# A change to a kernel

A Trainium2 kernel in Tile. Each change is traced through the code before it is run; then its result is given, and at the end why.

## The inputs

From the reference program:

~~~python
D_MODEL = 1024
BATCH = 1
SEQ = 2048
DEPTH = 1
N_MIXERS = 3
HEAD_DIM = 64
N_HEADS = D_MODEL // HEAD_DIM
REL_BUCKETS = 32
REL_MAX_DIST = 2048
Q_BLOCK = 128
LN_EPS = 1e-5
GLA_HEADS = 4
GLA_DK = D_MODEL // 2 // GLA_HEADS
GLA_DV = D_MODEL // GLA_HEADS
GLA_GATE_RANK = 16
GLA_TAU = 16.0
GLA_CHUNK = 64
GLA_IN = 2 * GLA_HEADS * GLA_DK + 2 * GLA_HEADS * GLA_DV + GLA_GATE_RANK
NSA_KV_GROUPS = 4
NSA_Q_PER_KV = N_HEADS // NSA_KV_GROUPS
CMP_LEN = 32
CMP_STRIDE = 16
CMP_HIDDEN = 256
SEL_LEN = 64
SEL_TOP = 16
WIN_LEN = 512
NSA_IN = N_HEADS * HEAD_DIM + 6 * NSA_KV_GROUPS * HEAD_DIM + 3 * N_HEADS
DIL_GROUPS = ((128, 1), (512, 4), (2048, 16))
DIL_IN = len(DIL_GROUPS) * 3 * N_HEADS * HEAD_DIM
D_FF = 2816
CONV_W = 3
DN_ALPHA = (2 * DEPTH) ** 0.25
DN_BETA = (8 * DEPTH) ** -0.25
kernel_name = "hybrid_gla_nsa_dilated_deepnorm"
_drawn_inputs = setup_inputs
def setup_inputs(seed: int = 0) -> dict:
    key = jax.random.key(seed)
    keys = iter(jax.random.split(key, 32))
    def nrm(shape, std):
        return std * jax.random.normal(next(keys), shape, jnp.float32)
    n_a, n_b, n_c = (len(range(m, DEPTH, N_MIXERS)) for m in range(N_MIXERS))
    D = D_MODEL
    hd = N_HEADS * HEAD_DIM
    return {
        'x': nrm((BATCH, SEQ, D), 1.0),
        'c': nrm((BATCH, D), 1.0),
        'rel_table': nrm((REL_BUCKETS, N_HEADS), 0.5),
        'mod_w': nrm((DEPTH, 2, D, 3 * D), 0.5 * D ** -0.5),
        'mod_b': nrm((DEPTH, 2, 3 * D), 0.02),
        'ln_g': 1.0 + nrm((DEPTH, 2, D), 0.02),
        'ln_b': nrm((DEPTH, 2, D), 0.02),
        'gla_w_in': nrm((n_a, D, GLA_IN), D ** -0.5),
        'gla_w_a2': nrm((n_a, GLA_GATE_RANK, GLA_HEADS * GLA_DK), GLA_GATE_RANK ** -0.5),
        'gla_b_a': nrm((n_a, GLA_HEADS * GLA_DK), 0.1),
        'gla_norm_g': 1.0 + nrm((n_a, GLA_DV), 0.02),
        'gla_w_o': nrm((n_a, GLA_HEADS * GLA_DV, D), DN_BETA * (GLA_HEADS * GLA_DV) ** -0.5),
        'nsa_w_in': nrm((n_b, D, NSA_IN), D ** -0.5),
        'nsa_cmp_pe': nrm((n_b, 2, CMP_LEN, HEAD_DIM), 0.1),
        'nsa_cmp_w1': nrm((n_b, 2, CMP_LEN * HEAD_DIM, CMP_HIDDEN), (CMP_LEN * HEAD_DIM) ** -0.5),
        'nsa_cmp_b1': nrm((n_b, 2, CMP_HIDDEN), 0.02),
        'nsa_cmp_w2': nrm((n_b, 2, CMP_HIDDEN, HEAD_DIM), CMP_HIDDEN ** -0.5),
        'nsa_w_o': nrm((n_b, hd, D), DN_BETA * hd ** -0.5),
        'dil_w_in': nrm((n_c, D, DIL_IN), D ** -0.5),
        'dil_w_o': nrm((n_c, hd, D), DN_BETA * hd ** -0.5),
        'ffn_w_up': nrm((DEPTH, D, 2 * D_FF), D ** -0.5),
        'ffn_conv_w': nrm((DEPTH, CONV_W, D_FF), CONV_W ** -0.5),
        'ffn_conv_b': nrm((DEPTH, D_FF), 0.02),
        'ffn_w_down': nrm((DEPTH, D_FF, D), DN_BETA * D_FF ** -0.5),
    }
def setup_inputs(seed=0):
    import zlib
    import numpy as np
    out = dict(_drawn_inputs(seed))
    spreads = {}
    factors = {'gla_b_a': 3.161, 'gla_norm_g': 21.464, 'ffn_conv_b': 8.0}
    for name, (base, spread) in spreads.items():
        noise = np.random.default_rng([zlib.crc32(name.encode()), seed]).standard_normal(out[name].shape)
        drawn = base * np.exp(spread * noise) if base else spread * noise
        out[name] = __import__('jax').numpy.asarray(drawn.astype(out[name].dtype))
    for name, factor in factors.items():
        out[name] = (out[name] * factor).astype(out[name].dtype)
    return out
~~~

## The kernel

This version passes the check below. Parts that the changes do not touch are left out, as marked.

~~~python
from contextlib import ExitStack
import concourse.bass as bass
import concourse.tile as tile
from concourse import mybir
from concourse.masks import make_identity
from concourse._compat import with_exitstack
F32 = mybir.dt.float32
F32R = mybir.dt.float32r
U32 = mybir.dt.uint32
AF = mybir.ActivationFunctionType
ALU = mybir.AluOpType
PSUM = bass.MemoryType.PSUM
DRAM = bass.MemoryType.DRAM
P = 128
D = 1024
S = 2048
KT = D // P
NH = 4
DV = 256
TB = 512
NTB = S // TB
CH = 64
DFF = 2816
NJ = DFF // P
# ... lines 25 to 31 left out
def kernel_body(
    ctx: ExitStack,
# ... lines 34 to 48 left out
    wup: bass.AP,
    cw: bass.AP,
    cb: bass.AP,
    wdn: bass.AP,
    out: bass.AP,
):
    nc = tc.nc
# ... lines 56 to 65 stand in the diff
        tc.add_manual_dep(later.ins, earlier.ins.name,
                          mybir.DependencyInfo(mybir.DependencyClass.NoSync, mybir.DependencyReason.DATA),
                          reason="issue order")
    def load_later(dst, src):
        order(load(dst, src), stream_loads[-1])
    def psum(tag, bufs=1):
# ... lines 72 to 77 stand in the diff
        if "last" in accs:
            order(nc.scalar.copy(h, src), accs["last"])
        else:
            nc.scalar.copy(h, src)
        return nc.vector.tensor_tensor(l, src if lsrc is None else lsrc, h.bitcast(F32), op=ALU.subtract)
    def mm3(po, a, b, first, last, resumed=False):
        nc.tensor.matmul(po, a[0], b[0], start=first, stop=False, skip_group_check=resumed)
        nc.tensor.matmul(po, a[0], b[1], start=False, stop=False, skip_group_check=resumed)
        nc.tensor.matmul(po, a[1], b[0], start=False, stop=last, skip_group_check=resumed)
# ... lines 87 to 93 left out
    def load_unit():
        raw = raw_tile()
        stream_loads.append(load(raw, stream[len(stream_loads)][0]))
        loaded.append(raw)
    def issue(n):
        while len(issued) < min(n, len(stream)):
            if not loaded:
                load_unit()
            raw = loaded.pop(0)
# ... lines 103 to 109 stand in the diff
        n = taken[0]
        taken[0] += 1
        issue(n + 1 + ahead[0])
        return issued[n]
    c_sb = const.tile([P, KT], F32, name="c_sb")
    load(c_sb, cT)
    mbs_sb = const.tile([P, 2, KT, 2], F32, name="mbs_sb")
    load(mbs_sb, mbs)
    cs = const.tile([P, KT], F32, name="cs")
    nc.scalar.activation(cs, c_sb, AF.Silu)
# ... lines 120 to 137 left out
    ba_sb = const.tile([P, NH], F32, name="ba_sb")
    ng_sb = const.tile([P, 2], F32, name="ng_sb")
    cw_sb = const.tile([P, NJ, 3], F32, name="cw_sb")
    cb_sb = const.tile([P, NJ], F32, name="cb_sb")
    halo = const.tile([P, NJ, 2], F32, name="halo")
    A2 = const.tile([P, KT], F32, name="A2")
    B2 = const.tile([P, KT], F32, name="B2")
# ... lines 145 to 150 stand in the diff
        raws = []
        for hf in range(2):
            raws.append(raw_tile("mraw"))
            load(raws[-1], mws[s, kt, hf])
        return raws
    def mod_cols(s, kts, raws=None, pool=True, after=None):
        raws = raws or [mod_load(s, kt) for kt in kts]
        for kt in kts:
            accs[s, kt] = t2p.tile([P, 2, 256], F32, tag="t2", name="macc")
        early, late = (3, 7) if after is None else (1, 3)
        for dk in range(KT):
            sc = cs[:, dk:dk + 1]
            for kt, raw in zip(kts, raws):
                acc = accs[s, kt]
                wk = raw[dk // 4].rearrange("p (k c) -> p k c", k=4)[:, dk % 4]
                if dk == 0:
                    i0 = nc.vector.tensor_scalar(acc[:, 0], wk, sc, None, op0=ALU.mult)
                    if after is not None:
                        order(i0, after)
                elif pool and dk == early:
                    nc.gpsimd.tensor_scalar(acc[:, 1], wk, sc, None, op0=ALU.mult)
                elif pool and dk == late:
                    tmp = smp.tile([P, 256], F32, tag="mtmp", name="mtmp", bufs=1)
                    nc.gpsimd.tensor_scalar(tmp, wk, sc, None, op0=ALU.mult)
                    nc.gpsimd.tensor_tensor(acc[:, 1], acc[:, 1], tmp, op=ALU.add)
                else:
                    accs["last"] = nc.vector.scalar_tensor_tensor(acc[:, 0], wk, sc, acc[:, 0],
                                                                  op0=ALU.mult, op1=ALU.add)
        for kt in kts:
            acc = accs[s, kt]
            if pool:
                (nc.gpsimd if after is None else nc.vector).tensor_tensor(acc[:, 1], acc[:, 0], acc[:, 1], op=ALU.add)
            accs[s, kt] = acc[:, 1 if pool else 0]
    def mod_fin(s, kt):
        acc = accs.pop((s, kt))
        pm = psum("w", 4)
# ... lines 187 to 189 left out
    def gate_step(s, dk, gs):
        if dk == 0:
            gs["acc"] = actp.tile([P, D], F32, tag="act", name="gacc")
        acc = gs["acc"]
        raw = raw_tile("graw")
        load(raw, mwg[s, dk])
        if dk == 0:
            nc.vector.tensor_scalar(acc, raw, cs[:, 0:1], None, op0=ALU.mult)
        else:
            nc.vector.scalar_tensor_tensor(acc, raw, cs[:, dk:dk + 1], acc, op0=ALU.mult, op1=ALU.add)
    def gate_end(s, G, gs):
        load(G, mbg[s:s + 1].partition_broadcast(P))
        for hf in range(2):
            pm = psum("w", 4)
# ... lines 204 to 209 stand in the diff
        steps.setdefault(u, []).append((fn, a))
    def tick():
        u = pos[0]
        pos[0] += 1
        for fn, a in steps.pop(u, []):
# ... lines 215 to 221 stand in the diff
            for pr in range(4):
                raw = raw_tile("xraw")
                load(raw, xT[tb, pr])
                for k in range(2):
                    kt = 2 * pr + k
                    r = raw[:, k * 512:k * 512 + 512]
                    nc.vector.tensor_scalar(r, r, md[:, 0, kt, 1:2], md[:, 0, kt, 0:1], op0=ALU.mult, op1=ALU.add)
                    t = act_tile("xm")
                    split(t[:, 0], t[:, 1], r)
                    xm.append(t)
            return xm
        G1 = ab.tile([P, D], F32, name="G1")
        def fold_G1(half):
            def f(raw):
                rv = raw.rearrange("p (k c) -> p k c", k=2)
                g = G1[:, None, half * 512:half * 512 + 512].to_broadcast([P, 2, 512])
                nc.gpsimd.tensor_tensor(rv, rv, g, op=ALU.mult)
            return f
        start = {}
        def start_loads(pr):
            w = [[actp.tile([P, 1024], F32, tag="act", name="mraw") for hf in range(2)] for i in range(2)]
# ... lines 243 to 249 stand in the diff
            stream.append((wab[n], None if n < 24 else fold_G1((n - 24) // 4)))
        start_loads(0)
        war = t2p.tile([P, KT, 16], F32, tag="t2", name="war")
        load(war, wa)
        for n in range(3):
            load_unit()
# ... lines 256 to 258 left out
        load(ba_sb, ba)
        load(ng_sb, ng)
        waw = ab.tile([P, KT, 96], F32R, name="waw")
        for r in range(3):
            order(nc.scalar.copy(waw[:, :, r * 32:r * 32 + 16], war), acc_last)
            nc.vector.tensor_tensor(waw[:, :, r * 32 + 16:r * 32 + 32], war,
                                    waw[:, :, r * 32:r * 32 + 16].bitcast(F32), op=ALU.subtract)
        w2s = ab.tile([96, 512], F32R, name="w2s")
        def make_w2s():
            w2r = t2p.tile([96, 512], F32, tag="t2", name="w2r")
            load(w2r, wa2)
            order(nc.scalar.copy(w2s, w2r), accs["last"])
            nc.vector.tensor_tensor(w2s[64:96], w2r[64:96], w2s[64:96].bitcast(F32), op=ALU.subtract)
# ... lines 272 to 283 left out
        for tb in range(1, NTB):
# ... lines 285 to 297 left out
                az = t2p.tile([P, TB], F32, tag="t2", name="az")
# ... lines 299 to 301 left out
                mn = t2p.tile([P, TB], F32, tag="t2", name="mn")
# ... lines 303 to 323 left out
            A3 = t2p.tile([96, TB], F32R, tag="t2", name="A3")
# ... lines 325 to 327 left out
        def gemm_a(xm):
            pa = psum("w", 4)
            mm_a(pa, xm, range(KT))
            return evac_a(pa)
        def gemm_start():
            banks = [psum("mm", 4) for _ in range(4)]
            pq, pk, pa = psum("w", 4), psum("w", 4), psum("w", 4)
# ... lines 335 to 394 left out
        def gemm_v(xm, tick):
# ... lines 396 to 401 left out
            tick()
            return v
        def gemm_f(xm):
            w = unit()
            wv = w.rearrange("p s (k c) -> p s k c", k=KT)
            po = psum("mm", 4)
            for kt in range(KT):
                mm3(po, (wv[:, 0, kt], wv[:, 1, kt]), (xm[kt][:, 0], xm[kt][:, 1]), kt == 0, kt == KT - 1)
            return po
        def gemm_q(xm, E, tick, pq=None):
            E1, E2, el = E
            pq = gemm_f(xm) if pq is None else pq
# ... lines 414 to 416 left out
            nc.vector.scalar_tensor_tensor(Q32[:, :, 0:64], qv[:, :, 0], QSCALE, ev[:, :, 0], op0=ALU.mult, op1=ALU.mult)
            nc.vector.scalar_tensor_tensor(Q32[:, :, 128:192], qv[:, :, 1], QSCALE, ev[:, :, 1], op0=ALU.mult, op1=ALU.mult)
            nc.vector.tensor_tensor(Q32[:, :, 64:128], Q32[:, :, 128:192],
                                    el[:, 0, :, None].to_broadcast([P, 4, 64]), op=ALU.mult)
            Q = ab.tile([P, 2, 4, 192], F32R, tag="Q", name="Q", bufs=2)
            split(Q[:, 0], Q[:, 1], Q32)
            tick()
            return Q
        def gemm_k(xm, E, tick, pk=None):
            E1, E2, el = E
# ... lines 427 to 433 stand in the diff
                nc.gpsimd.tensor_tensor(kk[:, :, c], kk[:, :, c],
                                        el[:, 1 + c, :, None].to_broadcast([P, 4, CH]), op=ALU.mult)
            tick()
            return KI, KI32
        def gemm_r(xm, tick):
            pr = gemm_f(xm)
            t = ab.tile([P, TB], F32, tag="sr", name="sr", bufs=4)
            a = nc.scalar.activation(t, pr, AF.Silu)
            order(a, exp_done[-1])
            silu_done.append(a)
            tick()
            return t
        def head_a(H):
# ... lines 447 to 453 stand in the diff
            H["at"] = []
            for g in range(2):
                pa = psum("w", 4)
                pav = pa[:, 0:384].rearrange("p (s c) -> p s c", s=2)
                for i in range(2):
                    s = 2 * g + i
                    tk = slice(s * P, s * P + P)
                    mm3(pav[:, i], (KI[:, 0, tk], KI[:, 1, tk]), (Q[:, 0, s], Q[:, 1, s]), True, True)
# ... lines 462 to 465 left out
                at = ab.tile([P, 2, 2, P], F32R, tag="at", name="at", bufs=2)
                split(at[:, 0], at[:, 1], am)
                H["at"].append(at)
        def head_b(H):
            h, v, KTt, el = H["h"], H["v"], H["KT"], H["el"]
            vs = slice((h % 2) * DV, (h % 2) * DV + DV)
            H["S"] = []
            for g in range(2):
                pst = psum("w", 4)
                for i in range(2):
                    s = 2 * g + i
                    H["S"].append(Shl[h])
                    if H["last"] and s == 3:
                        continue
                    tk = slice(s * P, s * P + P)
                    po = pst[:, i * DV:i * DV + DV]
                    mm3(po, (KTt[:, 0, tk], KTt[:, 1, tk]), (v[s][:, 0, vs], v[s][:, 1, vs]), True, True)
                for i in range(2):
# ... lines 484 to 486 left out
                    po = pst[:, i * DV:i * DV + DV]
                    if H["S"][s] is None:
                        nc.vector.tensor_copy(S32[:, h], po)
                    else:
                        nc.vector.scalar_tensor_tensor(S32[:, h], S32[:, h], el[:, 1, s:s + 1], po,
                                                       op0=ALU.mult, op1=ALU.add)
                    st1 = ab.tile([P, 2, DV], F32R, tag="Shl", name="Shl", bufs=8)
                    split(st1[:, 0], st1[:, 1], S32[:, h])
                    Shl[h] = st1
                    if i == 0:
                        H["S"][-1] = st1
# ... lines 498 to 504 stand in the diff
                at = H["at"][g]
                for i in range(2):
                    s = 2 * g + i
                    pos = po[:, i * DV:i * DV + DV]
                    st = H["S"][s]
                    mm3(pos, (at[:, 0, i], at[:, 1, i]), (v[s][:, 0, vs], v[s][:, 1, vs]), True, st is None)
                    if st is not None:
                        mm3(pos, (Q[:, 0, s, 0:128], Q[:, 1, s, 0:128]), (st[:, 0], st[:, 1]), False, True)
                sq = t2p.tile([P, DV], F32, tag="t2", name="sq")
                for i in range(2):
                    s = 2 * g + i
                    nc.scalar.activation(sq, po[:, i * DV:i * DV + DV], AF.Square, scale=1.0 / 16.0,
                                         accum_out=ss[:, s:s + 1])
                gs = slice(2 * g, 2 * g + 2)
                rsqrt_eps(ss[:, gs], ss[:, gs])
                for i in range(2):
                    s = 2 * g + i
                    nc.scalar.activation(on[:, s], po[:, i * DV:i * DV + DV], AF.Copy, scale=ss[:, s:s + 1])
            H["on"] = on
        def head_d(H):
            on = H["on"]
            for e in range(2):
                pt = psum("w", 4)
                for s in range(4):
                    nc.tensor.transpose(pt[:, s * P:s * P + P], on[:, s, e * P:e * P + P], ident)
                sr = H["sr"][e]
                nc.vector.scalar_tensor_tensor(sr, pt, ng_sb[:, e:e + 1], sr, op0=ALU.mult, op1=ALU.mult)
                gt = act_tile("gated")
                split(gt[:, 0], gt[:, 1], sr)
                H["gated"].append(gt)
# ... lines 535 to 541 stand in the diff
        def out_proj(tb, half, gated, zs, tick):
            cs_ = slice(half * 512, half * 512 + 512)
            banks = [psum("mm", 4) for _ in range(4)]
            for u in range(4):
                w = unit()
                wv = w.rearrange("p s (k c) -> p s k c", k=2)
                for t in range(4):
                    tk = slice(t * P, t * P + P)
# ... lines 550 to 553 left out
                if u < 3:
                    tick()
            for t in range(4):
                nc.vector.scalar_tensor_tensor(zs[t][:, cs_], zs[t][:, cs_], ALPHA, banks[t],
                                               op0=ALU.mult, op1=ALU.add)
                if half == 1:
                    normalise(zs[t])
                    store(zn_d[tb * 4 + t], zs[t])
            tick()
        def ln1_out(tb, zs, kts):
            for kt in kts:
                pt = psum("w", 4)
                for t in range(4):
                    nc.tensor.transpose(pt[:, t * P:t * P + P], zs[t][:, kt * P:kt * P + P], ident)
                xt = t2p.tile([P, TB], F32, tag="t2", name="xt")
                nc.vector.tensor_scalar(xt, pt, A2[:, kt:kt + 1], B2[:, kt:kt + 1], op0=ALU.mult, op1=ALU.add)
                store(xm2_d[tb][kt // 2][:, kt % 2], xt)
        def normalise(z):
            st = smp.tile([P, 2, 6], F32, tag="bst", name="bst")
# ... lines 573 to 588 left out
        def gate2():
            G2t = actp.tile([P, D], F32, tag="act", name="G2t")
            gate_end(1, G2t, gs2)
            store(G2_d, G2t)
            load(cw_sb, cw)
            load(cb_sb, cb)
        for tb in range(NTB):
            last = tb + 1 == NTB
            b = 32 * tb
            gated = []
            Hs = [dict(h=h, last=last, gated=gated) for h in range(NH)]
            for i, u in ((0, 6), (1, 8), (2, 18), (3, 20)):
                at_unit(b + u, head_a, Hs[i])
                at_unit(b + u + 1, head_b, Hs[i])
            for i, u in ((0, 8), (1, 10), (2, 20), (3, 22)):
                at_unit(b + u, head_c, Hs[i])
            for i, u in ((0, 10), (1, 12), (2, 22), (3, 24)):
                at_unit(b + u, head_d, Hs[i])
            if tb == 0:
                load(lnc, lncol)
                for k in range(8):
                    at_unit(5 + k, gate_step, 0, k, gs1)
                at_unit(13, gate_end, 0, G1, gs1)
                for kt in range(KT):
                    at_unit(13 + kt, mod_cols, 1, (kt,))
                    at_unit(14 + kt, mod_fin, 1, kt)
                at_unit(23, mod2)
            if tb == 1:
# ... lines 617 to 622 stand in the diff
                at_unit(b + 29, next_decays)
            pqk = {}
            if tb == 0:
                xm, A3, v0, pqk["pq"], pqk["pk"] = gemm_start()
                nxt["E"] = decays(A3)
            else:
                v0 = gemm_v(xm, tick)
            E = nxt["E"]
            for pr in range(2):
                v = v0 if pr == 0 else gemm_v(xm, tick)
                for h in (2 * pr, 2 * pr + 1):
                    H = Hs[h]
                    H["v"], H["el"] = v, E[h][2]
                    H["Q"] = gemm_q(xm, E[h], tick, pqk.pop("pq", None))
                    H["KI"], H["KK"] = gemm_k(xm, E[h], tick, pqk.pop("pk", None))
                for h in (2 * pr, 2 * pr + 1):
                    Hs[h]["sr"] = []
                    for e in range(2):
                        Hs[h]["sr"].append(gemm_r(xm, tick))
            zs = load_z(tb)
            if not last:
                at_unit(b + 32 + 2, ln1_out, tb, zs, range(0, 4))
                at_unit(b + 32 + 3, ln1_out, tb, zs, range(4, 8))
# ... lines 646 to 652 stand in the diff
        n = len(w)
        for k in range(n):
# ... lines 655 to 784 stand in the diff
            o = hc_d[hf]
            if j % 2 == 0:
                store(o[0][:, m], h0)
                held.append((h0, h1))
                return
            a11, a21 = held.pop()
            a12, a22 = h0, h1
# ... lines 792 to 847 stand in the diff
    def row(i, alpha=False):
        r = dn.tile([P, D], F32, name=f"row{i}")
        load(r, lnrow[i:i + 1].partition_broadcast(P))
# ... lines 851 to 857 stand in the diff
    def d_load():
        p, i, g = groups[len(dloaded)]
        n = min(2, NP - g)
# ... lines 861 to 867 stand in the diff
    def d_split():
# ... lines 869 to 875 stand in the diff
    def d_get(q):
        while len(dloaded) < min(q + 4, len(groups)):
            d_load()
        while len(dready) < min(q + 3, len(groups)):
            d_split()
        return dready[q]
    def init_acc(p, b, t):
# ... lines 883 to 889 stand in the diff
        nc.gpsimd.tensor_tensor(sm[:, 2:3], sm[:, 0:1], sm[:, 1:2], op=ALU.add)
        nc.gpsimd.tensor_scalar(sm[:, 2:3], sm[:, 2:3], -1.0 / D, None, op0=ALU.mult)
        sq = dn.tile([P, D], F32, tag="y", name="sq", bufs=3)
        y = dn.tile([P, D], F32, tag="y", name="y", bufs=3)
        nc.scalar.activation(sq, a, AF.Square, bias=sm[:, 2:3], accum_out=sm[:, 3:4])
        nc.vector.scalar_tensor_tensor(y, a, sm[:, 2:3], rows[2], op0=ALU.add, op1=ALU.mult)
        nc.gpsimd.tensor_scalar(sm[:, 3:4], sm[:, 3:4], 1.0 / D, EPS, op0=ALU.mult, op1=ALU.add)
        nc.gpsimd.tensor_tensor(sm[:, 3:4], sm[:, 3:4], mhalf[:, 0:1], op=ALU.pow)
        for half in range(2):
            cs_ = slice(half * 512, half * 512 + 512)
            nc.vector.scalar_tensor_tensor(y[:, cs_], y[:, cs_], sm[:, 3:4], rows[3][:, cs_],
                                           op0=ALU.mult, op1=ALU.add)
            store(outr[p * 8 + b * 4 + t][:, cs_], y[:, cs_])
# ... lines 903 to 908 stand in the diff
        for b in range(2):
            for t in range(4):
                acc[b, t] = init_acc(p, b, t)
        for i in ORDER:
            kind, b, half, whole = INTO[i]
            cs_ = slice(half * 512, half * 512 + 512)
# ... lines 915 to 917 left out
            def mms(t, gi, got):
                n = min(2, NP - 2 * gi)
                h, w = got
# ... lines 921 to 925 left out
            def evict(t):
                a, sm = acc[b, t]
                acc_out = {"accum_out": sm[:, half:half + 1]} if whole else {}
                nc.vector.scalar_tensor_tensor(a[:, cs_], bank[kind][t], 1.0, a[:, cs_],
                                               op0=ALU.mult, op1=ALU.add, **acc_out)
# ... lines 931 to 934 left out
            if outer:
                got = [d_get(q + gi) for gi in range(ng)]
# ... lines 937 to 940 left out
            else:
                for gi in range(ng):
                    got = d_get(q + gi)
# ... lines 944 to 948 left out
def _layout(i):
# ... lines 950 to 958 left out
    for pr in range(2):
# ... lines 960 to 963 left out
    for hf in range(2):
        units += pairs(wo[:, hf * 512:hf * 512 + 512])
    wu = f(i["ffn_w_up"])[0]
# ... lines 967 to 971 left out
    return dict(
# ... lines 973 to 981 left out
        wdn=f(i["ffn_w_down"])[0].reshape(NJ, P, D),
    )
def kernel(**inputs):
# ... lines 985 to 991 left out
    for name, a in _layout(inputs).items():
        a = _np.ascontiguousarray(a)
        arrays[f"in_{name}_dram"] = a
        args.append(nc.dram_tensor(f"in_{name}_dram", a.shape, _mybir.dt.from_np(a.dtype), kind="ExternalInput").ap())
    args.append(nc.dram_tensor("out_0_dram", (S, D), _mybir.dt.float32, kind="ExternalOutput").ap())
# ... lines 997 to 1000 left out
~~~

## The check

Each version is built for the chip and then run in the instruction-level simulator with its race detector on. The run must end, and the outputs must be finite and agree with the reference within bounds. A version can fail by a data race, a semaphore race, a deadlock, NaN or inf, wrong values, a read of memory that it has not written, or a refusal by the build. The simulator fills memory that was never written with NaN and refuses most reads of bytes that still belong to an earlier tile. Tile gives a tile its slot at its first write; tiles of one tag take their slots in the order in which the code first writes them, while other ready work may be reordered; a deadlock over slots is found when the kernel is built.

## Change 1, to the kernel above

~~~diff
--- before.py
+++ after.py
@@ -56,10 +56,11 @@
     load = nc.sync.dma_start
     store = nc.sync.dma_start
     const = ctx.enter_context(tc.tile_pool(name="const", bufs=1))
+    smp = ctx.enter_context(tc.tile_pool(name="smp", bufs=6))
     rawp = ctx.enter_context(tc.tile_pool(name="rawp", bufs=4))
     hlp = ctx.enter_context(tc.tile_pool(name="hlp", bufs=4))
     t2p = ctx.enter_context(tc.tile_pool(name="t2p", bufs=5))
-    smp = ctx.enter_context(tc.tile_pool(name="smp", bufs=6))
+    zp = ctx.enter_context(tc.tile_pool(name="zp", bufs=4))
     ps = ctx.enter_context(tc.tile_pool(name="ps", bufs=1, space=PSUM))
     dram = ctx.enter_context(tc.tile_pool(name="dram", bufs=1, space=DRAM))
     def order(later, earlier):
@@ -72,6 +73,14 @@
         return ps.tile([P, 512], F32, tag=tag, name="ps_" + tag, bufs=bufs)
     def raw_tile(name="raw"):
         return rawp.tile([P, 1024], F32, tag="raw", name=name)
+    def z_tile(name="z"):
+        return zp.tile([P, 1024], F32, tag="z", name=name)
+    turn = [0]
+    def hl_tile(tag=None):
+        if tag is None:
+            tag = ("h0", "h1", "h2", "h2")[turn[0] % 4]
+            turn[0] += 1
+        return hlp.tile([P, 2, 1024], F32R, tag=tag, name="hl", bufs=2 if tag == "h2" else 1)
     def act_tile(name):
         return actp.tile([P, 2, 512], F32R, tag="act", name=name)
     def split(h, l, src, lsrc=None):
@@ -103,7 +112,7 @@
             fold = stream[len(issued)][1]
             if fold is not None:
                 fold(raw)
-            hl = hlp.tile([P, 2, 1024], F32R, tag="hl", name="hl")
+            hl = hl_tile()
             split(hl[:, 0], hl[:, 1], raw)
             issued.append(hl)
     def unit():
@@ -145,6 +154,9 @@
     zn_d = [dram.tile([P, D], F32, name=f"zn_d{i}") for i in range(S // P)]
     hc_d = [[dram.tile([P, NP, 512], F32, name=f"hc_d{h}_{i}") for i in range(7)] for h in range(2)]
     wc_d = [dram.tile([P, NP, 512], F32, name=f"wc_d{i}") for i in range(7)]
+    wh_d = [dram.tile([P, 2, 1024], F32, name=f"wh_d{j}") for j in range(NJ)]
+    ws_d = [dram.tile([P, 2, 512], F32, name=f"ws_d{j}") for j in range(NJ)]
+    xt_d = [[[dram.tile([P, 1024], F32, name=f"xt_d{h}_{i}_{r}") for r in range(2)] for i in range(7)] for h in range(2)]
     xm2_d = [[dram.tile([P, 2, TB], F32, name=f"xm2_d{t}_{k}") for k in range(4)] for t in range(NTB)]
     G2_d = dram.tile([P, D], F32, name="G2_d")
     def mod_load(s, kt):
@@ -204,6 +216,23 @@
             sl = slice(hf * 512, hf * 512 + 512)
             nc.tensor.matmul(pm, ones, gs["acc"][:, sl], start=True, stop=True)
             nc.vector.scalar_tensor_tensor(G[:, sl], pm, 1.0, G[:, sl], op0=ALU.add, op1=ALU.add)
+    X_AT = ((0, 0), (1, 0), (1, 1), (0, 1))
+    def x_raw(hf, n, pr, r):
+        half, b = X_AT[n]
+        load(r, xm2_d[2 * hf + b][2 * half + pr].rearrange("p k t -> p (k t)"))
+    def x_pre(hf, pr):
+        b11, b21, b22, b12 = [z_tile("xp") for _ in range(4)]
+        for n, r in ((0, b11), (3, b12), (2, b22), (1, b21)):
+            x_raw(hf, n, pr, r)
+        sub = lambda o, a, b: nc.vector.tensor_tensor(o, a, b, op=ALU.subtract)
+        sub(b11, b12, b11)
+        store(xt_d[hf][4][pr], b11)
+        sub(b12, b22, b12)
+        store(xt_d[hf][6][pr], b12)
+        sub(b22, b22, b11)
+        store(xt_d[hf][5][pr], b22)
+        sub(b21, b21, b22)
+        store(xt_d[hf][3][pr], b21)
     steps = {}
     pos = [0]
     def at_unit(u, fn, *a):
@@ -215,7 +244,7 @@
             fn(*a)
     with ExitStack() as actx:
         ab = actx.enter_context(tc.tile_pool(name="ab", bufs=1, reuse_waits="tile"))
-        actp = actx.enter_context(tc.tile_pool(name="actp", bufs=20, reuse_waits="tile"))
+        actp = actx.enter_context(tc.tile_pool(name="actp", bufs=16, reuse_waits="tile"))
         xrow = x.rearrange("(t p) d -> t p d", p=P)
         def make_xm(tb):
             xm = []
@@ -243,7 +272,7 @@
             for hf in range(2):
                 for i in range(2):
                     load(w[i][hf], mws[0, 2 * pr + i, hf])
-            xr = actp.tile([P, 1024], F32, tag="act", name="xraw")
+            xr = z_tile("xraw")
             load(xr, xT[0, pr])
             start[pr] = w + [xr]
         for n in (4, 5, 0, 1, 2, 3, *range(6, 32)):
@@ -427,7 +456,7 @@
             pk = gemm_f(xm) if pk is None else pk
             KI32 = t2p.tile([P, TB], F32, tag="t2", name="KI32")
             nc.vector.tensor_tensor(KI32, pk, E2, op=ALU.mult)
-            KI = act_tile("KI")
+            KI = zp.tile([P, 2, 512], F32R, tag="z", name="KI")
             split(KI[:, 0], KI[:, 1], KI32)
             kk = KI32.rearrange("p (s c t) -> p s c t", s=4, c=2)
             for c in range(2):
@@ -447,7 +476,7 @@
             pt = psum("w", 4)
             for s in range(4):
                 nc.tensor.transpose(pt[:, s * P:s * P + P], H["KK"][:, s * P:s * P + P], ident)
-            KTt = act_tile("KTt")
+            KTt = zp.tile([P, 2, 512], F32R, tag="z", name="KTt")
             split(KTt[:, 0], KTt[:, 1], pt)
             H["KT"] = KTt
             KI, Q = H["KI"], H["Q"]
@@ -498,7 +527,7 @@
         def head_c(H):
             h, v, Q = H["h"], H["v"], H["Q"]
             vs = slice((h % 2) * DV, (h % 2) * DV + DV)
-            on = actp.tile([P, 4, DV], F32, tag="act", name="on")
+            on = zp.tile([P, 4, DV], F32, tag="z", name="on")
             ss = smp.tile([P, 4], F32, tag="ss", name="ss")
             for g in range(2):
                 po = psum("w", 4)
@@ -535,7 +564,7 @@
         def load_z(tb):
             zs = []
             for t in range(4):
-                z = actp.tile([P, D], F32, tag="act", name="z")
+                z = z_tile()
                 load(z, xrow[tb * 4 + t])
                 zs.append(z)
             return zs
@@ -617,6 +646,9 @@
                 for k in range(8):
                     at_unit(b + 4 + k, gate_step, 1, k, gs2)
                 at_unit(b + 12, gate2)
+            if tb == 2:
+                at_unit(b + 4, x_pre, 0, 0)
+                at_unit(b + 13, x_pre, 0, 1)
             if not last:
                 at_unit(b + 25, next_xm, tb + 1)
                 at_unit(b + 28, next_a)
@@ -646,7 +678,7 @@
             out_proj(tb, 0, gated, zs, tick)
             out_proj(tb, 1, gated, zs, tick)
             if last:
-                ln1_out(tb, zs, range(0, 8))
+                zs_last = zs
             else:
                 xm = nxt["xm"]
     def mmk(po, w, x, first):
@@ -655,130 +687,94 @@
             mm3(po, w[k], x[k], first and k == 0, k == n - 1, not first)
     def add(eng, o, a, b, op=ALU.add):
         return eng.tensor_tensor(o, a, b, op=op)
-    def hl_tile():
-        return hlp.tile([P, 2, 1024], F32R, tag="hl", name="hl")
     SUB = ALU.subtract
     with ExitStack() as uctx:
         up = uctx.enter_context(tc.tile_pool(name="up", bufs=1, reuse_waits="tile"))
-        def x_sums(hf):
-            X = [[None, None] for _ in range(7)]
-            def put(i, pr, src):
+        PROD = (0, 1, 5, 6, 4, 3, 2)
+        lo, hi = slice(0, 512), slice(512, 1024)
+        def x_stage(hf, i):
+            raws = []
+            for pr in range(2):
+                r = z_tile("xs") if hf == 1 or (len(staged) > 5 and len(staged) % 2) else raw_tile("xs")
+                staged.append(r)
+                if i < 3:
+                    x_raw(hf, i, pr, r)
+                else:
+                    load(r, xt_d[hf][i][pr])
+                raws.append(r)
+            return raws
+        staged = []
+        def x_fill(X, i, raws):
+            X[i] = []
+            for pr in range(2):
                 t = up.tile([P, 2, 1024], F32R, tag="x", name="xc", bufs=14)
-                split(t[:, 0], t[:, 1], src)
-                X[i][pr] = t
-            raws = [{}, {}]
-            for n, (what, pr) in enumerate((w, pr) for w in ((0, 0), (1, 0), (1, 1), (0, 1)) for pr in range(2)):
-                half, b = what
-                r = raw_tile("x2raw") if n in (1, 3, 5, 6) else up.tile([P, 1024], F32, tag="raw2", name="x2raw", bufs=3)
-                load(r, xm2_d[2 * hf + b][2 * half + pr].rearrange("p k t -> p (k t)"))
-                raws[pr][what] = r
-                if what[1] == 0:
-                    put(half, pr, r)
-                elif half == 1:
-                    put(2, pr, r)
-            for pr in range(2):
-                b11, b21, b22, b12 = (raws[pr][w] for w in ((0, 0), (1, 0), (1, 1), (0, 1)))
-                add(nc.vector, b11, b12, b11, SUB)
-                put(4, pr, b11)
-                add(nc.gpsimd, b12, b22, b12, SUB)
-                add(nc.vector, b22, b22, b11, SUB)
-                put(5, pr, b22)
-                add(nc.gpsimd, b21, b21, b22, SUB)
-            for pr in range(2):
-                put(6, pr, raws[pr][0, 1])
-                put(3, pr, raws[pr][1, 0])
-            def of(i):
-                return [(X[i][k // 2][:, 0, k % 2 * 512:k % 2 * 512 + 512],
-                         X[i][k // 2][:, 1, k % 2 * 512:k % 2 * 512 + 512]) for k in range(4)]
-            return [of(i) for i in range(7)]
-        G2 = up.tile([P, D], F32, name="G2")
-        load(G2, G2_d)
-        def w_load(j):
+                split(t[:, 0], t[:, 1], raws[pr])
+                for k in range(2):
+                    X[i].append((t[:, 0, k * 512:k * 512 + 512], t[:, 1, k * 512:k * 512 + 512]))
+        def w_load(hf, j):
             wu, wg = raw_tile("wu"), raw_tile("wg")
             load(wu, wup[2 * j])
             load(wg, wup[2 * j + 1])
-            return dict(wu=wu, wg=wg)
-        lo, hi = slice(0, 512), slice(512, 1024)
-        def w_a(W):
-            W["h0"] = hl_tile()
+            return dict(hf=hf, j=j, wu=wu, wg=wg)
+        def w_sums1(W):
+            if W["hf"] == 0:
+                W["s3"] = up.tile([P, 512], F32, tag="s3", name="s3")
+                add(nc.vector, W["s3"], W["wu"][:, lo], W["wg"][:, lo], SUB)
+            add(nc.vector, W["wg"][:, lo], W["wg"][:, lo], W["wg"][:, hi])
+        def w_h0(W):
+            W["h0"] = hl_tile("h0")
             split(W["h0"][:, 0], W["h0"][:, 1], W["wu"])
-            W["s3"] = up.tile([P, 512], F32, tag="s3", name="s3", bufs=2)
-            add(nc.gpsimd, W["s3"], W["wu"][:, lo], W["wg"][:, lo], SUB)
-        def w_b(W):
-            add(nc.gpsimd, W["wg"][:, lo], W["wg"][:, lo], W["wg"][:, hi])
-            W["h1"] = hl_tile()
+        def w_sums2(W):
+            if W["hf"] == 0:
+                add(nc.vector, W["wu"][:, lo], W["wg"][:, lo], W["wu"][:, lo], SUB)
+                add(nc.vector, W["wu"][:, hi], W["wu"][:, hi], W["wu"][:, lo], SUB)
+        def w_h2(W):
+            W["h2"] = hl_tile("h2")
+            if W["hf"] == 0:
+                split(W["h2"][:, 0], W["h2"][:, 1], W["wu"])
+                store(wh_d[W["j"]], W["h2"].bitcast(F32))
+            else:
+                load(W["h2"].bitcast(F32), wh_d[W["j"]])
+        def w_h3(W):
+            W["h3"] = up.tile([P, 2, 512], F32R, tag="h3", name="h3")
+            if W["hf"] == 0:
+                split(W["h3"][:, 0], W["h3"][:, 1], W["s3"])
+                store(ws_d[W["j"]], W["h3"].bitcast(F32))
+            else:
+                load(W["h3"].bitcast(F32), ws_d[W["j"]])
+        def w_h1(W):
+            W["h1"] = hl_tile("h1")
             split(W["h1"][:, 0], W["h1"][:, 1], W["wg"])
-        def w_c(W):
-            add(nc.gpsimd, W["wu"][:, lo], W["wg"][:, lo], W["wu"][:, lo], SUB)
-            add(nc.gpsimd, W["wu"][:, hi], W["wu"][:, hi], W["wu"][:, lo], SUB)
-            W["h2"] = hl_tile()
-            split(W["h2"][:, 0], W["h2"][:, 1], W["wu"])
-        def w_d(W):
-            W["h3"] = up.tile([P, 2, 512], F32R, tag="h3", name="h3", bufs=2)
-            split(W["h3"][:, 0], W["h3"][:, 1], W["s3"])
         WHERE = (("h0", 0), ("h0", 1), ("h2", 1), ("h1", 1), ("h1", 0), ("h2", 0), ("h3", 0))
-        def prod(W, X, i, po, first):
+        def prod(st, i, po, first):
             h, half = WHERE[i]
-            w = [(W[h][:, 0, half * 512 + k * P:half * 512 + k * P + P],
-                  W[h][:, 1, half * 512 + k * P:half * 512 + k * P + P]) for k in range(4)]
-            mmk(po, w, X[i], first)
+            t = st["W"][h]
+            w = [(t[:, 0, half * 512 + k * P:half * 512 + k * P + P],
+                  t[:, 1, half * 512 + k * P:half * 512 + k * P + P]) for k in range(4)]
+            mmk(po, w, st["X"][i], first)
+            if st["refill"] is not None:
+                x_fill(st["refill"], i, ahead_x.pop(0))
+                if len(nextx) > 0:
+                    ahead_x.append(x_stage(1, nextx.pop(0)))
         def keep(po, name):
             t = t2p.tile([P, 512], F32, tag="t2", name=name)
-            nc.scalar.copy(t, po)
-            return t
+            return t, nc.scalar.copy(t, po)
         def hid_tile(name):
-            return up.tile([P, 512], F32, tag="hid", name=name, bufs=6)
-        def conv(U, b, j):
+            return up.tile([P, 512], F32, tag="hid", name=name, bufs=5)
+        def conv_a(U, b, j):
             ct = hid_tile("ct")
             o = 512 * b
-            nc.vector.tensor_scalar(ct, U[:, o + 2:o + 514], cw_sb[:, j, 2:3], cb_sb[:, j:j + 1],
-                                    op0=ALU.mult, op1=ALU.add)
+            nc.scalar.activation(ct, U[:, o + 2:o + 514], AF.Identity, bias=cb_sb[:, j:j + 1], scale=cw_sb[:, j, 2:3])
+            return ct
+        def conv_b(ct, U, b, j):
+            o = 512 * b
             for i in (1, 0):
                 nc.vector.scalar_tensor_tensor(ct, U[:, o + i:o + i + 512], cw_sb[:, j, i:i + 1], ct,
                                                op0=ALU.mult, op1=ALU.add)
-            nc.scalar.activation(ct, ct, AF.Silu)
-            return ct
-        def first_part(hf, j, W, X, prev):
-            st = dict(j=j, hf=hf, W=W, X=X)
-            pa = psum("mm", 4)
-            st["pa"] = pa
-            prod(W, X, 0, pa, True)
-            p1 = keep(pa, "p1")
-            if prev is not None:
-                last_part(prev)
-            pb = psum("mm", 4)
-            prod(W, X, 1, pb, True)
-            U = up.tile([P, 1026], F32, tag="U", name="U")
-            st["U"] = U
-            if hf == 0:
-                nc.gpsimd.memset(U[:, 0:2], 0.0)
-            else:
-                nc.gpsimd.tensor_copy(U[:, 0:2], halo[:, j])
-            add(nc.vector, U[:, 2:514], pb, p1)
-            st["h0"] = conv(U, 0, j)
-            return st
-        def mid_part(st):
-            W, X, pa = st["W"], st["X"], st["pa"]
-            pc = psum("w", 4)
-            st["pc"] = pc
-            prod(W, X, 4, pc, True)
-            prod(W, X, 5, pa, False)
-            st["u2"] = keep(pa, "u2")
-            prod(W, X, 6, pa, False)
-            u3 = keep(pa, "u3")
-            add(nc.vector, u3, pc, u3)
-            st["g1"] = u3
-        def last_part(st):
-            W, X, pa, pc, U, j = st["W"], st["X"], st["pa"], st["pc"], st["U"], st["j"]
-            prod(W, X, 3, pa, False)
-            add(nc.vector, st["h0"], st["h0"], pa, ALU.mult)
-            prod(W, X, 2, pc, False)
-            add(nc.vector, U[:, 514:1026], pc, st["u2"])
-            if st["hf"] == 0:
-                nc.gpsimd.tensor_copy(halo[:, j], U[:, 1024:1026])
-            h1 = conv(U, 1, j)
-            add(nc.vector, h1, h1, st["g1"], ALU.mult)
-            hid_out(st["hf"], j, st["h0"], h1)
+        def silu(ct, after):
+            a = nc.scalar.activation(ct, ct, AF.Silu)
+            if after is not None:
+                order(a, after)
         held = []
         def hid_out(hf, j, h0, h1):
             m = j // 2
@@ -792,56 +788,130 @@
             store(o[1][:, m], a12)
             store(o[3][:, m], a22)
             s3 = hid_tile("hs3")
-            add(nc.gpsimd, s3, a11, a21, SUB)
+            add(nc.vector, s3, a11, a21, SUB)
             store(o[6][:, m], s3)
-            add(nc.gpsimd, a21, a21, a22)
+            add(nc.vector, a21, a21, a22)
             store(o[4][:, m], a21)
-            add(nc.gpsimd, a11, a21, a11, SUB)
+            add(nc.vector, a11, a21, a11, SUB)
             store(o[5][:, m], a11)
-            add(nc.gpsimd, a12, a12, a11, SUB)
+            add(nc.vector, a12, a12, a11, SUB)
             store(o[2][:, m], a12)
+        wd = []
+        def down_fold(m):
+            for n in range(2):
+                r = z_tile("wd")
+                load(r, wdn[2 * m + n])
+                wd.append(r)
+            for r in wd:
+                add(nc.vector, r, r, G2, ALU.mult)
         def down_sums(m):
-            ra, rb = [up.tile([P, 1024], F32, tag="raw2", name="wd", bufs=3) for _ in range(2)]
-            for n, r in ((0, ra), (1, rb)):
-                load(r, wdn[2 * m + n])
-                add(nc.gpsimd, r, r, G2, ALU.mult)
+            ra, rb = wd
+            wd.clear()
             store(wc_d[0][:, m], ra[:, lo])
             store(wc_d[1][:, m], rb[:, lo])
             store(wc_d[2][:, m], rb[:, hi])
             t3 = hid_tile("wt3")
-            add(nc.gpsimd, t3, rb[:, hi], ra[:, hi], SUB)
+            add(nc.vector, t3, rb[:, hi], ra[:, hi], SUB)
             store(wc_d[6][:, m], t3)
-            add(nc.gpsimd, ra[:, hi], ra[:, hi], ra[:, lo], SUB)
+            add(nc.vector, ra[:, hi], ra[:, hi], ra[:, lo], SUB)
             store(wc_d[4][:, m], ra[:, hi])
-            add(nc.gpsimd, ra[:, lo], rb[:, hi], ra[:, hi], SUB)
+            add(nc.vector, ra[:, lo], rb[:, hi], ra[:, hi], SUB)
             store(wc_d[5][:, m], ra[:, lo])
-            add(nc.gpsimd, rb[:, lo], rb[:, lo], ra[:, lo], SUB)
+            add(nc.vector, rb[:, lo], rb[:, lo], ra[:, lo], SUB)
             store(wc_d[3][:, m], rb[:, lo])
-        Wn = w_load(0)
-        for f in (w_a, w_b, w_c, w_d):
-            f(Wn)
+        def prev_gate(p):
+            prod(p, 3, p["pa"], False)
+            add(nc.vector, p["h0"], p["h0"], p["pa"], ALU.mult)
+        def prev_up(p):
+            prod(p, 2, p["pc"], False)
+            add(nc.vector, p["U"][:, 514:1026], p["pc"], p["u2"])
+            if p["hf"] == 0:
+                nc.gpsimd.tensor_copy(halo[:, p["j"]], p["U"][:, 1024:1026])
+            p["h1"] = conv_a(p["U"], 1, p["j"])
+        def prev_end(p, after):
+            silu(p["h1"], after)
+            add(nc.vector, p["h1"], p["h1"], p["g1"], ALU.mult)
+            hid_out(p["hf"], p["j"], p["h0"], p["h1"])
+        X0 = [None] * 7
+        XN = [None] * 7
+        first_x = list(PROD)
+        got = [x_stage(0, first_x.pop(0))]
+        W = w_load(0, 0)
+        w_sums1(W)
+        w_h0(W)
+        x_fill(X0, 0, got.pop(0))
+        w_sums2(W)
+        w_h2(W)
+        for i in PROD[1:]:
+            x_fill(X0, i, x_stage(0, i))
+            if i == 5:
+                w_h3(W)
+            if i == 1:
+                ln1_out(NTB - 1, zs_last, range(8))
+        nextx, ahead_x = list(PROD), []
+        todo = {6: [(x_pre, 1, 0)], 9: [(x_pre, 1, 1)]}
+        G2 = up.tile([P, D], F32, name="G2")
+        load(G2, G2_d)
         prev = None
-        for hf in range(2):
-            X = x_sums(hf)
-            for j in range(NJ):
-                W = Wn
-                more = hf == 0 or j + 1 < NJ
-                if more:
-                    Wn = w_load((j + 1) % NJ)
-                n = hf * NJ + j
-                if n % 4 == 1:
-                    down_sums(n // 4)
-                st = first_part(hf, j, W, X, prev)
-                if more:
-                    w_a(Wn)
-                    w_b(Wn)
-                mid_part(st)
-                if more:
-                    w_c(Wn)
-                    w_d(Wn)
-                prev = st
-                tick()
-        last_part(prev)
+        for n in range(2 * NJ):
+            hf, j = divmod(n, NJ)
+            Wn = w_load((n + 1) // NJ, (n + 1) % NJ) if n + 1 < 2 * NJ else None
+            if n == NJ - 2:
+                for _ in range(2):
+                    ahead_x.append(x_stage(1, nextx.pop(0)))
+            st = dict(j=j, hf=hf, W=W, X=X0 if hf == 0 else XN, refill=XN if n == NJ - 1 else None)
+            pa = st["pa"] = psum("mm", 4)
+            prod(st, 0, pa, True)
+            p1, _ = keep(pa, "p1")
+            if hf == 1 and j % 2 == 1:
+                down_fold(j // 2)
+            if Wn is not None:
+                w_sums1(Wn)
+            if prev is not None:
+                prev_gate(prev)
+            w_h1(W)
+            pb = psum("mm", 4)
+            prod(st, 1, pb, True)
+            U = st["U"] = up.tile([P, 1088], F32, tag="U", name="U", bufs=2)
+            if hf == 0:
+                nc.gpsimd.memset(U[:, 0:2], 0.0)
+            else:
+                nc.gpsimd.tensor_copy(U[:, 0:2], halo[:, j])
+            add(nc.vector, U[:, 2:514], pb, p1)
+            st["h0"] = conv_a(U, 0, j)
+            if Wn is not None:
+                w_h0(Wn)
+            conv_b(st["h0"], U, 0, j)
+            prod(st, 5, pa, False)
+            st["u2"], u2i = keep(pa, "u2")
+            silu(st["h0"], u2i)
+            if Wn is not None:
+                w_sums2(Wn)
+            if prev is not None:
+                prev_up(prev)
+            if Wn is not None:
+                w_h2(Wn)
+            if prev is not None:
+                conv_b(prev["h1"], prev["U"], 1, prev["j"])
+            prod(st, 6, pa, False)
+            u3, u3i = keep(pa, "u3")
+            if prev is not None:
+                prev_end(prev, u3i)
+            pc = st["pc"] = psum("w", 4)
+            prod(st, 4, pc, True)
+            add(nc.vector, u3, pc, u3)
+            st["g1"] = u3
+            if Wn is not None:
+                w_h3(Wn)
+            if hf == 1 and j % 2 == 1:
+                down_sums(j // 2)
+            for f, *a in todo.pop(n, ()):
+                f(*a)
+            prev, W = st, Wn
+        prev_gate(prev)
+        prev_up(prev)
+        conv_b(prev["h1"], prev["U"], 1, prev["j"])
+        prev_end(prev, None)
     dn = ctx.enter_context(tc.tile_pool(name="dn", bufs=1, reuse_waits="tile"))
     outr = out.rearrange("(t p) d -> t p d", p=P)
     ORDER = (0, 1, 4, 5, 6, 3, 2)
@@ -851,7 +921,6 @@
         if alpha:
             nc.vector.tensor_scalar(r, r, ALPHA, None, op0=ALU.mult)
         return r
-    rows = [row(i, i < 2) for i in range(4)]
     groups = [(p, i, g) for p in range(2) for i in ORDER for g in range(0, NP, 2)]
     flip = [0]
     dloaded, dready = [], []
@@ -861,7 +930,7 @@
         got = []
         for d in (hc_d[p][i], wc_d[i]):
             flip[0] += 1
-            r = raw_tile() if flip[0] % 2 else dn.tile([P, 1024], F32, tag="draw", name="draw", bufs=4)
+            r = raw_tile() if flip[0] % 2 else z_tile("draw")
             load(r[:, 0:n * 512], d[:, g:g + n].rearrange("p a c -> p (a c)"))
             got.append(r)
         dloaded.append((n, got))
@@ -869,7 +938,7 @@
         n, raws = dloaded[len(dready)]
         got = []
         for k, r in enumerate(raws):
-            use = hl_tile() if len(dready) % 3 == 0 else dn.tile([P, 2, 1024], F32R, tag="dhl", name="dhl", bufs=8)
+            use = hl_tile() if len(dready) % 3 == 2 and len(dready) > 2 else dn.tile([P, 2, 1024], F32R, tag="dhl", name="dhl", bufs=8)
             split(use[:, 0, 0:n * 512], use[:, 1, 0:n * 512], r[:, 0:n * 512])
             got.append(use)
         dready.append(got)
@@ -883,7 +952,7 @@
         a = dn.tile([P, D], F32, tag="acc", name="acc", bufs=10)
         load(a, zn_d[p * 8 + b * 4 + t])
         nc.vector.tensor_tensor(a, a, rows[0], op=ALU.mult)
-        nc.gpsimd.tensor_tensor(a, a, rows[1], op=ALU.add)
+        nc.vector.tensor_tensor(a, a, rows[1], op=ALU.add)
         sm = smp.tile([P, 4], F32, tag="lsm", name="lsm", bufs=12)
         return a, sm
     def ln2(p, b, t, a, sm):
@@ -903,6 +972,8 @@
     INTO = {0: ("A", 0, 0, False), 1: ("C", 0, 0, True), 4: ("C", 1, 1, False), 5: ("A", 0, 1, False),
             6: ("A", 1, 1, True), 3: ("A", 1, 0, True), 2: ("C", 0, 1, True)}
     q = 0
+    d_get(0)
+    rows = [row(i, i < 2) for i in range(4)]
     for p in range(2):
         bank = {"A": [None] * 4, "C": [None] * 4}
         acc = {}
~~~

### Trace

1. The diff, hunk by hunk.
   - Pools: `smp` moves up; new `zp` has tag `z`, 4 slots of 4 KiB.
   - `hl_tile` rotates over tags `h0` (1), `h1` (1), `h2` (2). `issue` uses it.
   - New DRAM tiles `wh_d`, `ws_d`, `xt_d`. New `x_raw` and `x_pre`.
   - `actp` goes from 20 to 16 slots. `xraw`, `KI`, `KTt`, `on` and `z` move to tag `z`.
   - `x_pre` is scheduled at units 68 and 77. The last block keeps `zs_last`.
   - Up phase: `x_stage`, `x_fill` and `w_*` are rewritten, tag `hid` goes from 6 to 5 slots, `U` gets 2 slots, the loop is reordered, and sums move from `nc.gpsimd` to `nc.vector`.
   - Down phase: `draw` moves to tag `z`, the `hl_tile` condition changes, and the rows load later.

2. Space. Up pool before, in bytes per partition: x 114688, raw2 12288, s3 4096, h3 8192, hid 12288, U 4128 (1026 words, padded), G2 4096, giving 159776. After: 114688 + 2048 + 4096 + 10240 + 8704 + 4096 = 143872, plus `zp` 16384 = 160256. The growth is 480 bytes. `hlp` stays at 32 KiB, and phase A exchanges 4 act slots for 4 z slots. The full total cannot be formed because of the unprinted constants, so the small growth is not pursued.

3. Does tag `act` still fit 16 slots in phase A? At unit b+25, `next_xm` writes 8 tiles while `gated` holds 8. The old `xm` has its last read in `gemm_r`, before tick 23. That is exactly 16. At tb=1 the count is xm 8, gated 4, gacc 1, G2t 1. It closes.

4. Tag `z` in phase A. The `z` tiles of block tb are last read by `at_unit(b + 32 + 3, ln1_out, tb, zs, range(4, 8))`, and KI of head 0 comes just before tick 5. At tick 8, KI1, KTt1 and on0 make 3. `load_z` after tick 23 meets on3 still live. Its fourth load waits for `head_d` at tick 24, which reads nothing of `zs`, and `out_proj` reads `zs` only at its end. No cycle.

5. `x_pre(0, 0)` at unit 64+4 needs four z slots. The z tiles of block 1 end at 64+3, and those same ticks store `xm2_d[1]`, so the source is written first. At unit 77, `on` of head 1 has ended at tick 76, and KI2 comes at 81. The differences b12-b11, b22-b12, b22-(new b11) and b21-(new b22) equal the removed ones and go to `xt_d` 4, 6, 5 and 3. Correct.

6. `gemm_start` under the rotation: stream entries 0 and 1 (n = 4, 5) take h0 and h1, and entry 4 needs h0 again. Whether that release hangs on later work lies in unprinted lines, so nothing is concluded.

7. Up-phase setup. `zs_last` holds all four z slots until `ln1_out(NTB - 1, zs_last, range(8))` at i=1. Does a stage want `z` sooner? `len(staged) > 5 and len(staged) % 2` is first true at 7, in i=6, after that call. For raw: two for stage 0 plus `wu`, `wg` is 4, and the fill frees the two of stage 0 before the next stage. It closes.

8. Weight slots in the loop.
   - `w_h0(Wn)` follows `prod(st, 1, ...)`, the last read of h0.
   - `w_h1(W)` follows `prev_gate` (product 3).
   - `w_h2(Wn)` follows `prev_up` (product 2), with 2 slots.
   - `w_h3(Wn)` follows product 6.
   - For hf=1, `wh_d[j]` and `ws_d[j]` were stored at hf=0.
   - `load(W["h2"].bitcast(F32), wh_d[W["j"]])` moves F32 to F32, hence no cast on the sync queue, where the Trainium skill's page on DMA allows none. Whether the build wants another producer for an F32R operand the Trainium skill does not say.

9. Refill at n=21. Products 0, 1, 5, 6, 4 run there, and 3, 2 run as `prev` at n=22, matching `PROD`. `ahead_x` holds two stages, four z tiles, each popped and split before the next stage is written. `down_fold` starts at n=23. It closes.

10. PSUM. pa takes products 0, 5, 6, 3 and pc takes 4, 2, as before, each opened with `start=first`. u2 is read after 0+5, u3 after 0+5+6. Values agree. Tag `t2` with 5 slots: u2, u3 of prev, then p1, u2 make 4 at most.

11. Tag `hid`, 5 slots: `conv_a` writes a `ct` in it, and `hs3` and `wt3` share it. By hand:
    - n=0: `st["h0"] = conv_a(U, 0, j)` writes h0(0). Live 1.
    - n=1: h0(1), then `prev_up` writes h1(0). Live 3. `prev_end` calls `hid_out` with j=0, which stores h0 and does `held.append((h0, h1))`, so both stay live.
    - n=2: `st["h0"] = conv_a(...)` writes h0(2), live 4. `prev_up` writes h1(1), live 5. All slots are full.
    - `prev_end(prev, u3i)` calls `hid_out` with j=1: a11=h0(0), a21=h1(0), a12=h0(1), a22=h1(1). It then runs `s3 = hid_tile("hs3")` and `add(nc.vector, s3, a11, a21, SUB)`, the first write of a sixth tile.

12. Can one of the five be released without `s3`?
    - a21 is read by that add itself, and is rewritten later by `add(nc.vector, a21, a21, a22)`.
    - a22 is released only after that rewrite, which must follow the read of a21 by the `s3` add.
    - a11 is read by the same add and later by `a11 = a21 - a11`.
    - a12 ends with `add(nc.vector, a12, a12, a11, SUB)`, after a11.
    - h0(2) is multiplied in `prev_gate` at n=3, goes into `held` there, and is released only by `hid_out` for j=3 at n=4. That call comes after h0(3), h1(2), h0(4) and h1(3), all later first writes of the tag behind `hs3`.

    None can be released, so the add waits for itself.

13. Could a reordering help by writing h0(2) after `hs3`? Its first write stands earlier in the code, under the same tag, and first writes of one tag keep code order. It does not help. In the removed code `last_part(prev)` ran before `conv(U, 0, j)` of the current j, with 6 slots: four operands and `hs3` made 5. The new order adds the current h0 and takes a slot away, so 6 are needed and 5 exist.

14. Remaining places. `d_split` moves `hl_tile` use to indices 5, 8, and so on. `d_get(0)` precedes the rows, whose first reader is `init_acc`. For `draw` on `z`, `d_get` loads up to 4 groups with 2 z tiles each, and the third waits for a split that needs only its own raws and a `hl` or `dhl` slot. No nearer fault is seen.

15. Weighing. The slot cycle on tag `hid` is met at n=2 of the up phase on every schedule. It is a wait of `hs3` on tiles whose release follows `hs3`, visible when the kernel is built. The F32R load by DMA and the small space growth are only possibilities. The forecast is a deadlock over slots.

Verdict before the run: it deadlocks (chance of passing: 4 in 100).

### Result

The version deadlocked.

~~~text
DeadlockException: Deadlock detected!
Tile hs3_8328 (needed by I-8329, InstTensorTensor from kernel.py::689) is waiting for a slot of tag 'hid' of pool 'up' (bufs=5); all of that tag's slots are held by ct_8015, ct_8129, ct_8167, ct_8264, ct_8302.
Tile U_8541 (needed by I-8542, InstMemset from kernel.py::877) is waiting for a slot of tag 'U' (without tag= or offset=, a tile's tag is its name) of pool 'up' (bufs=2); all of that tag's slots are held by U_8261, U_8406.
Tile hl_8691 (needed by I-8692, InstTensorCopy from kernel.py::88) is waiting for a slot of tag 'h0' of pool 'hlp' (bufs=1); all of that tag's slots are held by hl_8546.
Tile xc_10932 (needed by I-10933, InstTensorCopy from kernel.py::88) is waiting for a slot of tag 'x' of pool 'up' (bufs=14); all of that tag's slots are held by xc_7832, xc_7835, xc_7848, xc_7851, xc_7922, xc_7925, xc_7936, xc_7939, xc_7946, xc_7949, xc_7956, xc_7959, xc_7966, xc_7969.
Tile h3_8766 (needed by I-8767, InstTensorCopy from kernel.py::88) is waiting for a slot of tag 'h3' (without tag= or offset=, a tile's tag is its name) of pool 'up' (bufs=1); all of that tag's slots are held by h3_8631.
Tile p1_8652 (needed by I-8653, InstTensorCopy from kernel.py::761) is waiting for a slot of tag 't2' of pool 't2p' (bufs=5); all of that tag's slots are held by p1_8507, u2_8563, u3_8322, u3_8467, u3_8602.
Tile xs_10938 (needed by I-10939, InstDMACopy from kernel.py::703) is waiting for a slot of tag 'z' of pool 'zp' (bufs=4); all of that tag's slots are held by xs_10766, xs_10768, xs_10770, xs_10772.
Tile ps_mm_8673 (needed by I-8674, InstMatmult from kernel.py::93) is waiting for a slot of tag 'mm' of pool 'ps' (bufs=4); all of that tag's slots are held by ps_mm_8359, ps_mm_8494, ps_mm_8528, ps_mm_8639.
Tile hl_8805 (needed by I-8806, InstTensorCopy from kernel.py::88) is waiting for a slot of tag 'h1' of pool 'hlp' (bufs=1); all of that tag's slots are held by hl_8670.
[cut]
~~~

## Trying a fix

Steps 11 and 12 found it: `hs3_8328` waits for tag `hid` (bufs=5), whose five holders are the `ct` tiles counted there. A sixth place is needed; tag `t2` supplies it without bytes, and `wt3` meets at most three live `ct` tiles.

~~~diff
--- before.py
+++ after.py
@@ -788,5 +788,5 @@
             store(o[1][:, m], a12)
             store(o[3][:, m], a22)
-            s3 = hid_tile("hs3")
+            s3 = t2p.tile([P, 512], F32, tag="t2", name="hs3")
             add(nc.vector, s3, a11, a21, SUB)
             store(o[6][:, m], s3)
~~~

Tag `hid` then peaks at five `ct` tiles. In `t2`, `hs3` joins at most u2, u3 and the previous u3, four of five slots, and leaves after its store without needing a later `t2` tile. Pool sizes stay unchanged. The other waits in the printed message look like consequences of the first. The remaining risks are the F32R operands loaded by DMA and the unprinted lines, which the deadlock may have hidden. Chance of passing: 80 in 100.

The patched version passed the check.

The run confirms that moving `hs3` to tag `t2` is enough for the check; the patched version was not run on a chip. It cures the fault for the check: tag `hid` keeps its 5 slots and has to hold only `ct` tiles and `wt3`. No added `order` call and no undone line; spare room in `t2` is given up. The pass also settles the forecast's doubts about space, F32R loads and unprinted lines for this check. `wt3` needs no mending.

## Why change 1 failed

The rule is that of the check: a tile gets its slot at its first write, and first writes of one tag keep code order. Before the change, `last_part(prev)` stood before the current block's `conv(U, 0, j)`, and tag `hid` had 6 slots for at most five tiles, `hs3` included.

On a chip. The build stops while the instructions are being ordered, so no program exists and nothing reaches a chip.

The trace in hindsight. Steps 11 and 12 decided it, and the message and the patched version's pass bear them out.

Step 10 holds as an upper bound: in code order p1 of st is read before u2 of st is written, and u2 of prev is read before u3 of st is written, so those tiles need no more than 3 slots of tag `t2` at once. That spare room is what the patched version uses.

Step 14 is false where it gives each group of `d_load` "2 z tiles each". `flip[0]` alternates within a group, so each group takes one raw tile and one z tile, and four groups fill the four slots of each tag without a wait for a split. Its conclusion does not depend on this.

Step 6 rests on left-out lines. The patched version keeps the rotation of step 6 and the F32R loads of step 8, and its pass settles both doubts for the check.

To carry over. When a software-pipelined loop is reordered or a tag loses a slot, count that tag's live tiles at each first write, including operands held over iterations and the temporary whose own instruction must run before any of them is released.
